# A stack of attention, recurrent and gated feed-forward token-mixing layers

A Trainium2 kernel in Tile, and a series of changes to it. Each change is traced through the code, then its result is given.

The kernel keeps the residual `HT` in SBUF and passes it through layers a, b, c and a again, and then through two pairs of `layer_mix` and `layer_ffn`. Weights arrive by DMA through `chunk`, in the order that `_tile_order` lists, and are split into high and low parts, so that `mm3` forms each product with three matmuls into one PSUM bank. In `layer_mix`, `units` yields costs of PE work, and the `Flow` clock emits queued steps (`rope`, `scores`, `turn`, `values`) when they fall due. PE's order is therefore the order of the trace, under `manual_schedule`; the other engines follow recorded dependences and the slots of each tag. `values` writes the attention outputs into the `M` tiles, which `post_norm` projects through `by_parts` into `Y`.

## The inputs

The reference program's inputs, by name, type and shape:

~~~text
x: float32 [1, 256, 1024]
meta: float32 [16, 1024]
norm_gain: float32 [4, 1024]
a_w_in: float32 [2, 1024, 2560]
a_q_gain: float32 [2, 64]
a_k_gain: float32 [2, 64]
a_sinks: float32 [2, 16]
a_w_out: float32 [2, 1024, 1024]
b_w_in: float32 [1, 1024, 8208]
b_conv_w: float32 [1, 4, 2048]
b_conv_b: float32 [1, 2048]
b_gate_bias: float32 [1, 16]
b_h_gain: float32 [1, 2048]
b_w_out: float32 [1, 2048, 1024]
c_w_in: float32 [1, 1024, 4096]
c_gamma: float32 [4, 1024]
c_o_gain: float32 [1, 1024]
c_w_out: float32 [1, 1024, 1024]
positions_2: int32 [1, 256]
w_in_2: float32 [2, 1024, 2660]
b_forget_2: float32 [2, 4]
g_mla_q_2: float32 [2, 192]
w_mla_q_up_2: float32 [2, 192, 384]
g_mla_kv_2: float32 [2, 128]
w_mla_kv_up_2: float32 [2, 128, 512]
w_out_2: float32 [2, 1024, 1024]
g_pre_mix_2: float32 [2, 1024]
g_post_mix_2: float32 [2, 1024]
w_gate_2: float32 [2, 1024, 2816]
w_up_2: float32 [2, 1024, 2816]
w_down_2: float32 [2, 2816, 1024]
g_pre_ffn_2: float32 [2, 1024]
g_post_ffn_2: float32 [2, 1024]
~~~

## The kernel

This version passes the check below. Parts that the changes do not touch are left out, as marked.

~~~python
from contextlib import ExitStack
import numpy as np
import concourse.bass as bass
import concourse.tile as tile
from concourse import mybir
from concourse._compat import with_exitstack
F32 = mybir.dt.float32
F32R = mybir.dt.float32r
BF = mybir.dt.bfloat16
I32 = mybir.dt.int32
U8 = mybir.dt.uint8
AF = mybir.ActivationFunctionType
ALU = mybir.AluOpType
AX = mybir.AxisListType.X
P = 128
DM = 1024
KD = DM // P
NM = 16
S = 256
T = NM + S
EPS = 1e-6
NEG = -1e30
NFF = 22
LATE = 7
MT = "f"
D_LQ, D_LK, D_FG, D_FT = 1, 2, 3, 4
D_QT, D_VT, D_SC, D_ST, D_PT, D_VA, GAP, START = 1.5, 1.5, 2, 1, 3, 1.5, 4, 12
CH = (4, 0)
MORE = (3,)
HOLD = 3
BANKS = ("mm", "s", "mm", "s", "mm", "t", "g")
THETA = 10000.0
WB = 4
WR = 5
PB = {"mm": 3, "s": 2, "t": 1, "g": 1, "a": 1}
BLOCKS = ((0, 16), (16, 144), (144, 272))
MT = "fi"
def _tile_order():
    seq = []
    for i in range(4):
        if i in (0, 3):
            seq += [(f"a{i}", KD, 2)] * 10 + [(f"ao{i}", 4, 4)] * 4
        elif i == 1:
            seq += [("bg", KD, 1)] + [("b", KD, 2)] * 32 + [("bo", 14, 1)] * 8 + [("bo", 2, 8)]
        else:
            seq += [("c", KD, 2)] * 16 + [("co", 4, 4)] * 2 + [("co", 2, 8)] * 2
    for l in range(2):
        seq += [(f"i{l}", KD, 2)] * 5 + [(f"up{l}", 0, 0)] + [(f"i{l}", KD, 2)] * 5 + [(f"i{l}", KD, 1)]
        seq += [(f"o{l}", 6, 2)] * 4 + [(f"o{l}", 2, 8)] + [(f"f{l}", KD, 2)] * NFF
        seq += [(f"d{l}", 11, 1)] * 16
    return seq
UPC = 2 * 512 + 768
def _cols(kt, nt):
    return kt * nt * P if kt else UPC
def _wtotal():
    return sum(P * _cols(kt, nt) for _, kt, nt in _tile_order())
class Cols:
    def __init__(self):
        self.n = 0
        self.at = {}
        self.size = {}
    def add(self, name, n):
        self.at[name] = self.n
        self.size[name] = n
        self.n += n
        return self
SM = Cols()
# ... lines 68 to 71 left out
CS = Cols()
# ... lines 73 to 76 left out
CB = Cols()
# ... lines 78 to 82 left out
    def put(name, a):
        if name in CB.at:
            cb[:, CB.at[name]:CB.at[name] + a.shape[1]] = a
        else:
            c[:, CS.at[name]:CS.at[name] + a.shape[1]] = a
# ... lines 88 to 163 left out
def kernel_body(ctx: ExitStack, tc: tile.TileContext, xt: bass.AP, pos: bass.AP, small: bass.AP,
# ... lines 165 to 168 left out
    V = nc.vector
    G = nc.gpsimd
    PE = nc.tensor
    cp = ctx.enter_context(tc.tile_pool(name="cp", bufs=1))
    wp = ctx.enter_context(tc.tile_pool(name="wp", bufs=3))
    dp = ctx.enter_context(tc.tile_pool(name="dp", bufs=2, space=bass.MemoryType.DRAM))
    pmx = ctx.enter_context(tc.tile_pool(name="pmx", bufs=1, space=bass.MemoryType.PSUM))
    sm = cp.tile([P, SM.n], F32, name="sm")
    nc.sync.dma_start(sm, small)
    HT = cp.tile([P, KD, T], F32, name="HT")
    for k in range(0, KD, 2):
        nc.sync.dma_start(HT[:, k:k + 2, :], xt[:, k:k + 2, :])
    def smc(name, i, n=1):
        o = SM.at[name] + i
        return sm[:, o:o + n]
    ones = cp.tile([P, P], F32, name="ones")
    V.memset(ones, 1.0)
    mid = cp.tile([P, 4], F32, name="mid")
    G.memset(mid, 0.0)
    G.memset(mid[:, 1:2], 1.0)
    K = {}
    def load_consts(names, name):
        o, n = CS.at[names[0]], sum(CS.size[x] for x in names)
        t = cp.tile([P, n], F32, name=name)
# ... lines 193 to 196 left out
    def load_masks(names, name):
        o, n = CB.at[names[0]], sum(CB.size[x] for x in names)
        t = cp.tile([P, n // 2], I32, name=name)
        nc.sync.dma_start(t, cstb[:, o // 2:(o + n) // 2])
        for x in names:
            K[x] = t.bitcast(BF)[:, CB.at[x] - o:CB.at[x] - o + CB.size[x]]
    def first_consts():
        if "ident" not in K:
            load_consts(("ident", "blk", "permH", "E", "cosA", "sinA", "sel0", "inv", "sgnH", "sgnM", "selM", "selN"),
                        "ce")
    def load_cmask():
        t = cp.tile([P, 2 * T], I32, name="cmask")
        nc.sync.dma_start(t, cstm)
        K["cmask"] = t.bitcast(U8)
    seq = order or _tile_order()
    state = {"i": 0, "off": 0, "n": 0}
    SUB = 8
    def POOL(tag, n):
        return tag[0] == "a" and n >= 3 or tag[0] == "i" and n >= 3 or tag[:2] == "up" or tag[0] == "f" and n == 2
    class Chunk:
        def __init__(self, kt, n):
            self.kt = kt
            self.parts = []
        def hi(self, b):
            return self.parts[b // SUB][0][:, (b % SUB) * P:(b % SUB + 1) * P]
        def lo(self, b):
            return self.parts[b // SUB][1][:, (b % SUB) * P:(b % SUB + 1) * P]
    def chunk(tag):
# ... lines 225 to 232 left out
        for c0 in range(0, n, SUB * P):
            c1 = min(n, c0 + SUB * P)
            raw = wp.tile([P, SUB * P], F32, name="wraw", bufs=WR)
# ... lines 236 to 238 left out
            hi = pool.tile([P, SUB * P], F32R, name=x + "hi", bufs=bufs)
            lo = pool.tile([P, SUB * P], F32R, name=x + "lo", bufs=bufs)
# ... lines 241 to 253 left out
    def mm3(ps, c, b, xh, xl, first, last):
        PE.matmul(ps, c.hi(b), xh, start=first, stop=False)
        PE.matmul(ps, c.hi(b), xl, start=False, stop=False)
        PE.matmul(ps, c.lo(b), xh, start=False, stop=last)
# ... lines 258 to 272 left out
    def mx(tag):
        return pmx.tile([P, 512], F32, name="p" + tag, bufs=PB[tag])
    NR = ((-0.703952253, 0.703952253 * 2.38924456), (-0.5 * (1 + 3.1e-7), 1.5 * (1 + 3.1e-7)))
# ... lines 276 to 282 left out
    def token_sums(ps, col, src, cuts):
        for b, c0 in enumerate(cuts):
            for i, t in enumerate(src):
                PE.matmul(ps[:, col + b:col + b + 1], t[:, c0:c0 + P], ones[:, 0:1], start=i == 0,
                          stop=i == len(src) - 1)
    def spread(ps, r, col, cuts):
        done = 0
        for b, c0 in enumerate(cuts):
            PE.matmul(ps[:, done:c0 + P], r[:, col + b:col + b + 1].to_broadcast([P, P]),
                      K["ident"][:, done - c0:], start=True, stop=True)
            done = c0 + P
    CUT_T, CUT_S = (0, 128, 144), (0, 128)
    XH = cp.tile([P, KD, T], F32R, name="XH")
    XL = cp.tile([P, KD, T], F32R, name="XL")
    def mview(wk, n, w):
        return (wk.tile([P, n, w], F32R, name="MH", bufs=1), wk.tile([P, n, w], F32R, name="ML", bufs=1))
    def sum_squares(ps, k, src, wk, n, late=False, cuts=None):
        sq = wk.tile([P, n if late else T], F32, name="nsq", bufs=KD if late else 3)
# ... lines 301 to 307 left out
        elif k == 0:
            acc["t"] = wk.tile([P, T], F32, name="nsa", bufs=1)
# ... lines 310 to 317 left out
    def keep_warm(src, n):
        ps = mx("s")
        for _ in range(n):
            PE.matmul(ps[:, :P], ones, src[:, :P], start=True, stop=True)
    def sum_late(ps, k, src, wk):
        sq = wk.tile([P, S], F32, name="nsl", bufs=4)
        acc["last"] = act(sq, src, AF.Square).ins
        if k == 0:
            acc["t"] = wk.tile([P, S], F32, name="nsb", bufs=1)
            acc["first"] = sq
        elif k < 5:
            G.tensor_tensor(acc["t"], sq, acc["first"] if k == 1 else acc["t"], op=ALU.add)
        elif k < KD - 1:
            acc[k] = sq
        else:
            token_sums(ps, 0, (acc["t"], acc[5], acc[6]), CUT_S)
            token_sums(ps, 2, (sq,), CUT_S)
            keep_warm(sq, 8)
    acc = {}
    ENG = {mybir.EngineType.DVE, mybir.EngineType.Activation}
    def norm_in(wk, g, gi, t0, upd=None, cuts=None):
# ... lines 339 to 341 left out
        def lo(k):
            acc["lo"] = V.scalar_tensor_tensor(XL[:, k, t0:], HT[:, k, t0:], smc(g, gi + k),
                                               XH[:, k, t0:].bitcast(F32), op0=ALU.mult, op1=ALU.subtract).ins
# ... lines 345 to 360 left out
        if cuts:
            R = wk.tile([P, T], F32, name="R", bufs=1)
            rs = wk.tile([P, 3, len(cuts)], F32, name="rtok", bufs=1)
# ... lines 364 to 369 left out
        Vv = wk.tile([P, T], F32, name="Vv", bufs=1)
        V.tensor_scalar(Vv[:, t0:], ps, 1.0 / DM, EPS, op0=ALU.mult, op1=ALU.add)
        R = wk.tile([P, T], F32, name="R", bufs=1)
        tmp = wk.tile([P, T], F32, name="rt", bufs=1)
        rsqrt(R[:, t0:], tmp[:, t0:], Vv[:, t0:])
        return R, Vv
    def silu2(wk, dst, ps, R, name):
        n = ps.shape[1]
        zr = wk.tile([P, T], F32, name=name + "r", bufs=2)
        V.tensor_mul(zr[:, :n], ps, R)
        th = wk.tile([P, T], F32, name=name + "t", bufs=2)
        act(th[:, :n], zr[:, :n], AF.Tanh, scale=0.5)
        V.scalar_tensor_tensor(dst, th[:, :n], 1.0, zr[:, :n], op0=ALU.add, op1=ALU.mult)
    def split_scaled(M, k, sl, src, c):
        hi, lo = M[0][:, k, sl], M[1][:, k, sl]
        act(hi, src, AF.Copy, scale=c)
        V.scalar_tensor_tensor(lo, src, c, hi.bitcast(F32), op0=ALU.mult, op1=ALU.subtract)
    def layer_a(i, j):
# ... lines 388 to 390 left out
        with tc.tile_pool(name=f"A{i}", bufs=2, reuse_waits="tile") as wk:
            R, Vv = norm_in(wk, "ng", 8 * i, 0)
            eV = wk.tile([P, T], F32, name="eV", bufs=1)
            V.tensor_scalar(eV, Vv, EPS, None, op0=ALU.mult)
            OS = wk.tile([P, 8, T], F32, name="OS", bufs=1)
            early[:] = ["mm", "mm", "mm", "s", "s"]
            M = mview(wk, 8, T)
            sc = [0]
            for hf in range(2):
# ... lines 400 to 405 left out
                sq = wk.tile([P, T], F32, name="sq")
                act(sq, psk, AF.Square)
                kg = wk.tile([P, T], F32, name="kg", bufs=1)
# ... lines 409 to 411 left out
                qq = wk.tile([P, T], F32, name="qq", bufs=1)
                V.scalar_tensor_tensor(qq, pss[:, :T], 1.0 / 64, eV, op0=ALU.mult, op1=ALU.add)
                rk = wk.tile([P, T], F32, name="rk", bufs=1)
                tmp = wk.tile([P, T], F32, name="rt", bufs=1)
# ... lines 416 to 419 left out
                a = wk.tile([P, T], F32, name="ra")
                b = wk.tile([P, T], F32, name="rb")
                V.tensor_mul(a, kg, K["cosA"])
                V.tensor_mul(b, pr[:, :T], K["sinA"])
                kp = wk.tile([P, 2, T], F32, name="kp")
# ... lines 425 to 428 left out
                vr = wk.tile([P, T], F32, name="vr", bufs=1)
                V.tensor_mul(vr, psv, R)
                vt = wk.tile([P, 3, P], F32, name="vt")
# ... lines 432 to 436 left out
                qp = wk.tile([P, 4, T], F32, name="qp")
                qq = wk.tile([P, T], F32, name="qq8", bufs=1)
                for n in range(4):
# ... lines 440 to 442 left out
                    sq = wk.tile([P, T], F32, name="sq")
                    act(sq[:, q0:], psq, AF.Square)
                    qg = wk.tile([P, T], F32, name="qg")
# ... lines 446 to 452 left out
                    a = wk.tile([P, T], F32, name="ra")
                    b = wk.tile([P, T], F32, name="rb")
# ... lines 455 to 457 left out
                rq = wk.tile([P, T], F32, name="rq", bufs=1)
                tmp = wk.tile([P, T], F32, name="rt", bufs=1)
                rsqrt(rq[:8, q0:], tmp[:8, q0:], qq[:8, q0:])
                rqT = wk.tile([P, 3, 8], F32, name="rqT")
# ... lines 462 to 469 left out
                if not last:
# ... lines 471 to 474 left out
                    s3 = wk.tile([P, 8, NM], F32, name="s3", bufs=1)
# ... lines 476 to 479 left out
                    st = wk.tile([P, 4, 8], F32, name="st", bufs=1)
# ... lines 481 to 496 left out
                    pT0 = wk.tile([P, P], F32, name="pT0", bufs=1)
# ... lines 498 to 503 left out
                for bq in (1, 2):
# ... lines 505 to 509 left out
                    pT = wk.tile([P, 2, 2, 4, P], F32, name="pT", bufs=1)
                    for n in range(4):
# ... lines 512 to 516 left out
                        st = wk.tile([P, 8], F32, name="sta", bufs=3)
# ... lines 518 to 525 left out
                        p_ = wk.tile([P, 2, 256], F32, name="p_", bufs=3)
# ... lines 527 to 552 left out
            for n in range(8):
# ... lines 554 to 556 left out
                zs = wk.tile([P, T], F32, name="zs", bufs=4)
# ... lines 558 to 560 left out
            w_out(f"ao{i}", ((4, 4), (4, 4)), M, q0)
    def by_parts(tag, parts, M, q0, q1, take):
        k0 = 0
        for x, (kt, nt) in enumerate(parts):
            for n in range(KD):
                if n % nt == 0:
                    c = chunk(tag)
                assert c.kt == kt
                take(x, n, proj(c, n % nt, M, q0, q1, k0))
                yield
            k0 += kt
    def add_out(q0):
        def take(x, n, ps):
            V.tensor_add(HT[:, n, q0:], HT[:, n, q0:], ps)
        return take
    def w_out(tag, parts, M, q0):
        for _ in by_parts(tag, parts, M, q0, T, add_out(q0)):
            pass
    def layer_b():
        with tc.tile_pool(name="B", bufs=2, reuse_waits="tile") as wk:
            R, _ = norm_in(wk, "ng", 8, 0, cuts=CUT_T)
            M = mview(wk, 16, T)
# ... lines 583 to 588 left out
            gt = wk.tile([P, T], F32, name="gt", bufs=1)
# ... lines 590 to 592 left out
            ab = wk.tile([P, T], F32, name="ab", bufs=1)
            V.tensor_scalar(ab[0:8], fx, -1.0, None, op0=ALU.mult)
            lf = wk.tile([P, T], F32, name="lf", bufs=1)
# ... lines 596 to 600 left out
            aa = wk.tile([P, T], F32, name="aa", bufs=1)
            zz = wk.tile([P, T], F32, name="zz", bufs=1)
# ... lines 603 to 606 left out
            mm_ = wk.tile([P, 2, T], F32, name="mm_", bufs=1)
# ... lines 608 to 612 left out
            dr = dp.tile([8, 2, T], F32, name="drb")
# ... lines 614 to 617 left out
            bT = wk.tile([P, 3, 8], F32, name="bT", bufs=1)
            nc.scalar.copy(bT[:NM, 0, :], pt[:NM, 0:8])
            nc.scalar.copy(bT[:, 1:3, :], pt[:, 8:24].rearrange("p (a b) -> p a b", a=2))
            SC = 0.25 * 128.0 ** -0.5
            for h in range(8):
                nb = wk.tile([P, 2, T], F32, name="nb")
                nc.gpsimd.dma_start(nb, dr[h:h + 1].to_broadcast([P, 2, T]))
                c0_ = wk.tile([P, T], F32, name="c0", bufs=1)
                c1_ = wk.tile([P, S], F32, name="c1", bufs=1)
                c2_ = wk.tile([P, P], F32, name="c2", bufs=1)
# ... lines 628 to 637 left out
                for n in range(2):
                    ps = proj(c, n, (XH, XL), 0, T)
                    raw = wk.tile([P, T + 3], F32, name="cv")
                    G.memset(raw[:, 0:3], 0.0)
                    V.tensor_mul(raw[:, 3:], ps, R)
                    ac = wk.tile([P, T], F32, name="ac", bufs=1)
# ... lines 644 to 648 left out
                    th = wk.tile([P, T], F32, name="th")
                    act(th, ac, AF.Tanh, scale=0.5)
                    r = wk.tile([P, T], F32, name=f"qk{n}")
# ... lines 652 to 655 left out
                vt = wk.tile([P, 3, 2, P], F32, name="vt")
                for n in range(2):
                    ps = proj(c, n, (XH, XL), 0, T)
                    vr = wk.tile([P, T], F32, name="vr", bufs=1)
# ... lines 660 to 673 left out
                def contract(ps, l0, l1, l2):
                    PE.matmul(ps[:, :T], l0, c0_[:NM], start=True, stop=False)
                    PE.matmul(ps[:, 16:T], l1, c1_, start=False, stop=False)
                    PE.matmul(ps[:, 144:T], l2, c2_, start=False, stop=True)
                cs = wk.tile([P, T], F32, name="cs", bufs=1)
# ... lines 679 to 685 left out
                dd = wk.tile([P, T], F32, name="dd", bufs=1)
# ... lines 687 to 691 left out
                n2 = wk.tile([P, 2, T], F32, name="n2")
                sq = wk.tile([P, 2, T], F32, name="sq", bufs=1)
                for n in range(2):
# ... lines 695 to 697 left out
                    og = wk.tile([P, T], F32, name="og")
# ... lines 699 to 706 left out
                rs = wk.tile([P, T], F32, name="rs", bufs=1)
                tmp = wk.tile([P, T], F32, name="rt", bufs=1)
                rsqrt(rs, tmp, dd)
                c = chunk("b")
                for n in range(2):
                    ps = proj(c, n, (XH, XL), 0, T)
                    zs = wk.tile([P, T], F32, name="zs")
# ... lines 714 to 718 left out
    def layer_c():
        with tc.tile_pool(name="C", bufs=2, reuse_waits="tile") as wk:
            R, _ = norm_in(wk, "ng", 16, 0, cuts=CUT_T)
            M = mview(wk, 8, T)
            early[:] = ["mm", "mm", "mm", "s", "s"]
            gm = smc("gam", 0, 32).rearrange("p (t g) -> p t g", g=4)
            lbt = wk.tile([P, 8, 8], F32, name="lbt", bufs=1)
# ... lines 726 to 736 left out
            cc = wk.tile([P, 3, 8], F32, name="cc", bufs=1)
# ... lines 738 to 758 left out
            def make(h):
                s = dict(h=h)
                def q_(ps):
                    s["q2"] = wk.tile([P, T], F32, name="q2", bufs=4)
                    silu2(wk, s["q2"], ps, R, "q")
                def f_(ps):
                    fr = wk.tile([P, T], F32, name="fr")
                    V.tensor_mul(fr, ps, R)
                    act(fr, fr, AF.Tanh, scale=0.5)
                    tot = wk.tile([P, T], F32, name="tot", bufs=4)
                    V.tensor_scalar(tot, fr, cc[:, 1, h:h + 1], cc[:, 0, h:h + 1], op0=ALU.mult, op1=ALU.add)
                    ks = wk.tile([P, T], F32, name="ks", bufs=4)
                    V.tensor_scalar(ks, fr, cc[:, 2, h:h + 1], cc[:, 1, h:h + 1], op0=ALU.mult, op1=ALU.add)
                    PT = wk.tile([P, 400], F32, name="PT", bufs=4)
                    G.memset(PT[:, 0:T], 0.0)
                    qp = wk.tile([P, T], F32, name="qp", bufs=4)
                    G.tensor_tensor(qp, s["q2"], tot, op=ALU.mult)
                    s.update(tv=tot, ks=ks, PT=PT, qp=qp)
                def v_(ps):
                    vr = wk.tile([P, T], F32, name="vr")
                    V.tensor_mul(vr, ps, R)
                    def turn():
                        vt = wk.tile([P, 3, P], F32, name="vt", bufs=4)
# ... lines 782 to 788 left out
                def z_(ps):
                    s["zs"] = wk.tile([P, T], F32, name="zs", bufs=4)
                    silu2(wk, s["zs"], ps, R, "z")
                return s, [steps_of(u) for u in (q_, f_, v_, z_)]
            def level(s, l):
# ... lines 794 to 815 left out
                tn = wk.tile([P, T // 2], F32, name=f"tn{l % 2}", bufs=4)
                V.tensor_tensor(tn[:, :nt], tvv[:, :, 0], tvv[:, :, 1], op=ALU.mult)
                s["tv"] = tn[:, 1:] if l == 4 else tn
            def finish(hs):
                def across(s):
                    ks, qp, PT = s["ks"], s["qp"], s["PT"]
                    qx = wk.tile([P, P], F32, name="qx")
# ... lines 823 to 828 left out
                    pm = wk.tile([P, T], F32, name="pm")
# ... lines 830 to 832 left out
                def values(s):
# ... lines 834 to 838 left out
                    sq = wk.tile([P, T], F32, name="sq")
                    act(sq, po[:, :T], AF.Square)
                    o2 = wk.tile([P, T], F32, name="o2", bufs=4)
# ... lines 842 to 844 left out
                def sums():
                    rs = wk.tile([P, 3, 6], F32, name="rs")
# ... lines 847 to 853 left out
                def out(s):
                    pr = mx("g")
                    spread(pr, *s["rs"], CUT_T)
                    V.tensor_mul(s["o2"], s["o2"], pr[:, :T])
                    split_scaled(M, s["h"], slice(0, T), s["o2"], 0.25)
# ... lines 859 to 864 left out
            def output():
                for x, _ in enumerate(by_parts("co", ((4, 4), (2, 8), (2, 8)), M, 0, T, add_out(0))):
                    if x < KD or x % 2:
                        yield
# ... lines 869 to 895 left out
    for n in ("cosH", "sinH", "cosM", "cosK", "sinM"):
        rt[n] = cp.tile([P, S], F32, name=n)
    def rope_tables(wk):
        pi_ = wk.tile([P, S], I32, name="pi")
        nc.gpsimd.dma_start(pi_, pos.to_broadcast([P, S]))
        ang = wk.tile([P, S], F32, name="ang")
        G.tensor_copy(ang, pi_)
        G.tensor_scalar(ang, ang, K["inv"], None, op0=ALU.mult)
        ah = wk.tile([P, S], F32R, name="ah")
        G.tensor_copy(ah, ang)
        G.tensor_tensor(ang, ang, ah.bitcast(F32), op=ALU.subtract)
        tr = wk.tile([P, S], F32, name="tr")
        G.memset(tr, 0.0)
        pr = wk.tile([P, S], F32, name="pr")
        nf = wk.tile([P, S], F32, name="nf")
        MAGIC = 1.5 * 2.0 ** 23
        def frac(x):
            G.tensor_scalar(nf, x, MAGIC, -MAGIC, op0=ALU.add, op1=ALU.add)
            G.tensor_tensor(x, x, nf, op=ALU.subtract)
# ... lines 915 to 946 left out
    Y = cp.tile([P, KD, S], F32, name="Y")
    RP = cp.tile([P, 3, 2], F32, name="RP")
    def post_norm(wk, tag, M, g, gi, down=False, step=None):
        pss = mx("a")[:, :S]
        if down:
            for n in range(KD):
                ps = mx("mm")[:, :S]
                for x in range(2):
                    c = chunk(tag)
                    for k in range(11):
                        mm3(ps, c, k, M[0][:, 11 * x + k, :], M[1][:, 11 * x + k, :], x + k == 0,
                            x == 1 and k == 10)
                sum_late(pss, n, ps, wk)
                nc.scalar.copy(Y[:, n], ps)
        else:
            def take(x, n, ps):
                if x == 0:
                    nc.scalar.copy(Y[:, n], ps)
                else:
                    V.tensor_add(Y[:, n], Y[:, n], ps)
                    sum_late(pss, n, Y[:, n], wk)
                step(x, n)
            for _ in by_parts(tag, ((6, 2), (2, 8)), M, 0, S, take):
                pass
        def begin():
            V.tensor_scalar(RP[:, 2], pss[:, :2], 1.0 / DM, EPS, op0=ALU.mult, op1=ALU.add)
            V.scalar_tensor_tensor(RP[:, 0], pss[:, 2:4], 1.0 / DM, RP[:, 2], op0=ALU.mult, op1=ALU.add)
            rsqrt(RP[:, 1], RP[:, 2], RP[:, 0])
            acc["rs"] = mx("g")[:, :S]
            spread(acc["rs"], RP[:, 1], 0, CUT_S)
        def tile_(k, eng):
            V.scalar_tensor_tensor(Y[:, k], Y[:, k], smc(g, gi + k), acc["rs"], op0=ALU.mult, op1=ALU.mult)
            eng.tensor_tensor(HT[:, k, NM:], HT[:, k, NM:], Y[:, k], op=ALU.add)
        return begin, tile_
    class Flow:
        def __init__(self, start):
            self.t = self.now = self.n = 0
            self.due = []
            self.start = start
            self.turn = 0
        def later(self, units, fn):
            self.n += 1
            self.due.append((max(self.now, self.start) + units, self.n, fn))
        def in_turn(self, units, gap, fn):
            at = max(max(self.now, self.start) + units, self.turn)
            self.turn = at + gap
            self.n += 1
            self.due.append((at, self.n, fn))
        def unit(self, w=1):
            self.t += w
            while self.due and min(self.due)[0] <= self.t:
                x = min(self.due)
                self.due.remove(x)
                self.now = x[0]
                x[2]()
            self.now = self.t
        def rest(self):
            while self.due:
                self.unit()
    def layer_mix(l, upd):
        tg = f"i{l}"
        X = (XH, XL)
        with tc.tile_pool(name=f"M{l}", bufs=2, reuse_waits="tile") as wk:
            acc["pool"] = wk
            Rf, _ = norm_in(wk, "gpm", 8 * l, NM, upd, CUT_S if upd else None)
            R = Rf[:, NM:]
            M = mview(wk, 8, S)
            if "causal" not in K:
                load_consts(("permM", "ones192", "dilN"), "cl")
                if "identb" not in K:
                    load_masks(("identb",), "cd")
                load_masks(("causal", "dil"), "cb")
            tiles = {"n": 0, "c": None}
            early[:] = ["mm", "mm", "mm", "s", "s", "t"]
            fl = Flow(START)
            def tile_(use):
                if tiles["n"] % 2 == 0:
                    tiles["c"] = chunk(tg)
                tiles["n"] += 1
                for ps in halves(tiles["c"], (tiles["n"] - 1) % 2, X, NM, T):
                    if ps is not None:
                        use(ps)
                    yield 1
            def together(uses):
                cs = [chunk(tg) for _ in range(len(uses) // 2)]
                tiles["n"] = len(uses)
                ps = [mx(early.pop(0))[:, :S] for _ in uses]
                for k in range(KD):
                    for x in range(len(uses)):
                        mm3(ps[x], cs[x // 2], x % 2 * KD + k, X[0][:, k, NM:], X[1][:, k, NM:], k == 0, k == KD - 1)
                    yield len(uses) / 4
                for f, p in zip(uses, ps):
                    f(p)
            def W(name, w=S, bufs=2):
                return wk.tile([P, w], F32, name=name, bufs=bufs)
            def rope(src, cos, sin, perm, dst=None):
                pr = mx("g")
                PE.matmul(pr[:, :S], perm, src, start=True, stop=True)
                a, b = W("ra"), W("rb")
                V.tensor_mul(a, src, cos)
                V.tensor_mul(b, pr[:, :S], sin)
                if dst is not None:
                    V.tensor_add(dst, a, b)
                return a, b
            zc, zx, zk = (W(n, bufs=1) for n in ("zc", "zx", "zk"))
            lat = {}
            def lat_norm(name, parts, n):
                pss = mx("g")
                for y, (t, o, _) in enumerate(parts):
                    sq = wk.tile([P, S if upd else T], F32, name="nsq", bufs=KD if upd else 3)[:, :S]
                    act(sq, t, AF.Square)
                    PE.matmul(pss[:, :S], o, sq, start=y == 0, stop=y == len(parts) - 1)
                qv = W("qv", bufs=1)
                V.tensor_scalar(qv, pss[:, :S], 1.0 / n, EPS, op0=ALU.mult, op1=ALU.add)
                rs = W("rs", bufs=1)
                tmp = W("rtm")
                rsqrt(rs, tmp, qv)
                res = []
                for y, (t, _, g) in enumerate(parts):
                    u = W("lu")
                    V.scalar_tensor_tensor(u, t, g, rs, op0=ALU.mult, op1=ALU.mult)
                    hi = wk.tile([P, S], F32R, name=f"lh{n}{y}", bufs=1)
                    lo = wk.tile([P, S], F32R, name=f"ll{n}{y}", bufs=1)
                    nc.scalar.copy(hi, u)
                    V.tensor_sub(lo, u, hi.bitcast(F32))
                    res.append((hi, lo))
                lat[name] = res
            fg = wk.tile([P, S], F32, name="fg", bufs=1)
            fe = wk.tile([P, S], F32, name="fe", bufs=1)
            fc = wk.tile([P, S], F32, name="fc", bufs=1)
            nb = wk.tile([P, 4, S], F32, name="nb", bufs=1)
            cumT = wk.tile([P, 2, 4], F32, name="cumT", bufs=1)
            def gates():
                f4, e4 = fg[96:100], fe[96:100]
                V.tensor_scalar(f4, zx[96:100], smc("bf", l)[96:100], None, op0=ALU.add)
                V.tensor_scalar(e4, f4, -1.0, None, op0=ALU.mult)
                V.tensor_tensor(e4, e4, f4, op=ALU.min)
                act(e4, e4, AF.Exp)
                act(e4, e4, AF.Ln, bias=1.0)
                V.scalar_tensor_tensor(f4, f4, 0.0, e4, op0=ALU.min, op1=ALU.subtract)
                V.memset(e4, 0.0)
                V.tensor_tensor_scan(fc[96:100], f4, e4, 0.0, op0=ALU.add, op1=ALU.add)
                V.tensor_scalar(f4, fc[96:100], -1.0, None, op0=ALU.mult)
                dr = dp.tile([4, S], F32, name="drf")
                nc.gpsimd.dma_start(dr, f4)
                for h in range(4):
                    nc.gpsimd.dma_start(nb[:, h], dr[h:h + 1].to_broadcast([P, S]))
            def gates_turn():
                pt = mx("t")
                for b in range(2):
                    PE.transpose(pt[:, 4 * b:4 * b + 4], fc[96:100, b * P:(b + 1) * P], K["ident"][96:100, 96:100])
                nc.scalar.copy(cumT, pt[:, :8].rearrange("p (a b) -> p a b", a=2))
            def latents(q_):
                uses = [lambda ps, t=t: V.tensor_mul(t, ps, R) for t in (zc, zx, zk)]
                yield from together(uses + [q_])
                fl.later(D_LQ, lambda: lat_norm("q", [(zc, ones, smc("gq", 2 * l)),
                                                      (zx, K["ones192"], smc("gq", 2 * l + 1))], 192))
                fl.later(D_LK, lambda: lat_norm("k", [(zk, ones, smc("gkv", l))], 128))
                fl.later(D_FG, gates)
                fl.later(D_FG + D_FT, gates_turn)
            def value(ps, scaled, then):
                vr = W("vr")
                if scaled:
                    V.tensor_mul(vr, ps, R)
                else:
                    nc.scalar.copy(vr, ps)
                def turn():
                    vt = wk.tile([P, 2, P], F32, name="vt", bufs=3)
                    pt = mx("t")
                    for y in range(2):
                        PE.transpose(pt[:, y * P:(y + 1) * P], vr[:, y * P:(y + 1) * P], K["ident"])
                    nc.scalar.copy(vt, pt[:, :S].rearrange("p (a b) -> p a b", a=2))
                    then(vt)
                fl.later(D_VT, turn)
            def attend(kind, mt, p, qf, vt):
                pts = [wk.tile([P, 2, S], F32, name="pT0"), wk.tile([P, 2, P], F32, name="pT1")]
                def scores(b):
                    nk = P * (b + 1)
                    ps = mx("s")
                    sv = ps[:, :2 * nk].rearrange("p (h k) -> p h k", h=2)
                    qf(sv, b, nk)
                    if kind == "dil" and b == 1:
                        PE.matmul(sv, K["identb"], K["dil"][:, None, :].to_broadcast([P, 2, S]), start=False,
                                  stop=True)
                    else:
                        PE.matmul(sv[:, :, b * P:nk], K["identb"], K["causal"][:, None, :].to_broadcast([P, 2, P]),
                                  start=False, stop=True)
                    st = wk.tile([P, 6], F32, name="st", bufs=3)
                    nm, dn, rd = (st[:, 2 * x:2 * x + 2] for x in range(3))
                    if kind == "fox":
                        sb = wk.tile([P, 2, S], F32, name="sb", bufs=1)
                        for x in range(2):
                            h = 2 * p + x
                            tb = W("tb")
                            G.tensor_scalar(tb[:, :nk], nb[:, h, :nk], cumT[:, b, h:h + 1], None, op0=ALU.add)
                            V.tensor_tensor(sb[:, x, :nk], sv[:, x], tb[:, :nk], op=ALU.add)
                        sv = sb[:, :, :nk]
                    V.tensor_reduce(nm, sv, axis=AX, op=ALU.max, negate=True)
                    p_ = wk.tile([P, 2, S], F32, name="p_")
                    for x in range(2):
                        if kind == "dil":
                            act(p_[:, x, :nk], sv[:, x], AF.Exp, bias=nm[:, x:x + 1])
                            V.scalar_tensor_tensor(p_[:, x, :nk], p_[:, x, :nk], 1.0,
                                                   K["dilN"][:, P * b:P * b + nk], op0=ALU.mult, op1=ALU.mult,
                                                   accum_out=dn[:, x:x + 1])
                        else:
                            act(p_[:, x, :nk], sv[:, x], AF.Exp, bias=nm[:, x:x + 1], accum_out=dn[:, x:x + 1])
                    V.reciprocal(rd, dn)
                    for x in range(2):
                        V.tensor_scalar(p_[:, x, :nk], p_[:, x, :nk], rd[:, x:x + 1], None, op0=ALU.mult)
                    fl.later(D_PT, lambda: turn(b, p_))
                    if b == 0:
                        fl.later(D_ST, lambda: scores(1))
                def turn(b, p_):
                    pt = mx("t")
# ... lines 1162 to 1167 left out
                    if b == 1:
                        nc.scalar.copy(pts[1], ptv[:, 1])
                        fl.later(D_VA, values)
                def values():
                    po = mx("a")
                    for x in range(2):
                        xs = slice(64 * x, 64 * x + 64)
                        PE.matmul(po[xs, :S], vt[:, 0, xs], pts[0][:, x], start=True, stop=False)
                    for x in range(2):
                        xs = slice(64 * x, 64 * x + 64)
                        PE.matmul(po[xs, P:S], vt[:, 1, xs], pts[1][:, x], start=False, stop=True)
                    hi, lo = M[0][:, mt, :], M[1][:, mt, :]
                    nc.scalar.copy(hi, po[:, :S])
                    V.tensor_sub(lo, po[:, :S], hi.bitcast(F32))
                return lambda: scores(0)
            def heads(kind, base, p):
                d = {}
                def q_(ps):
                    qr = W("qr", bufs=3)
                    V.scalar_tensor_tensor(qr, ps, 0.125, R, op0=ALU.mult, op1=ALU.mult)
                    if kind == "fox":
                        d["q"] = qr
                        return
                    d["q"] = W("q_", bufs=3)
                    fl.later(D_QT, lambda: rope(qr, rt["cosH"], rt["sinH"], K["permH"], d["q"]))
                def k_(ps):
                    kp = wk.tile([P, 2, S], F32, name="kp")
                    d["k"] = kp
                    G.memset(kp[64:128, 0, :], 0.0)
                    G.memset(kp[0:64, 1, :], 0.0)
                    if kind == "fox":
                        for x in range(2):
                            xs = slice(64 * x, 64 * x + 64)
                            V.tensor_mul(kp[xs, x, :], ps[xs], R[xs])
                        return
                    kr_ = W("krr")
                    V.tensor_mul(kr_, ps, R)
                    def turn():
                        a, b = rope(kr_, rt["cosH"], rt["sinH"], K["permH"])
                        for x in range(2):
                            xs = slice(64 * x, 64 * x + 64)
                            V.tensor_add(kp[xs, x, :], a[xs], b[xs])
                    fl.later(D_QT, turn)
                def qf(sv, b, nk):
                    PE.matmul(sv, d["q"][:, b * P:(b + 1) * P], d["k"][:, :, :nk], start=True, stop=False)
                if kind == "dil" and p == 0:
                    yield from latents(q_)
                else:
                    yield from tile_(q_)
                yield from tile_(k_)
                yield from tile_(lambda ps: value(ps, True, lambda vt: fl.in_turn(
                    D_SC, GAP, attend(kind, base + p, p, qf, vt))))
            def latent():
                kr = W("kr", bufs=1)
                rope(zx, rt["cosK"], rt["sinM"], K["permM"], kr)
                cu = chunk(f"up{l}")
                SCM = 96.0 ** -0.5
                ql, kl = Y[:, 0:4], Y[:, 4:8]
                cq, ck = lat["q"], lat["k"]
                for h in range(4):
                    ps = mx("mm")[:, :S]
                    for k in range(2):
                        mm3(ps, cu, 4 * k + h, cq[k][0], cq[k][1], k == 0, k == 1)
                    qs = W("qr", bufs=3)
                    act(qs, ps, AF.Copy, scale=SCM)
                    fl.later(D_QT, lambda qs=qs, h=h: rope(qs, rt["cosM"], rt["sinM"], K["permM"], ql[:, h]))
                    yield 0.5
                for h in range(4):
                    ps = mx("mm")[:, :S]
                    mm3(ps, cu, 8 + h, ck[0][0], ck[0][1], True, True)
                    V.tensor_add(kl[:, h], ps, kr)
                    yield 0.25
                for p in range(2):
                    ps = mx("mm")[:, :S]
                    mm3(ps, cu, 12 + p, ck[0][0], ck[0][1], True, True)
                    def qf(sv, b, nk, p=p):
                        for x in range(2):
                            PE.matmul(sv[:, x], ql[:, 2 * p + x, b * P:(b + 1) * P], kl[:, 2 * p + x, :nk], start=x == 0,
                                      stop=False)
                    value(ps, False, lambda vt, p=p, qf=qf: fl.in_turn(D_SC, GAP, attend("mla", 2 + p, p, qf, vt)))
                    yield 0.25
            def units():
                for p in range(2):
                    yield from heads("dil", 0, p)
                more = heads("fox", 4, 0)
                for _ in range(2):
                    yield next(more)
                yield from latent()
                yield from more
                yield from heads("fox", 4, 1)
                for p in range(2):
                    yield from heads("moba", 6, p)
            with tc.manual_schedule(engines={mybir.EngineType.PE}):
                for w in units():
                    fl.unit(w)
                def step(x, n):
                    if x == 0:
                        fl.unit(1.5)
                    if n == KD - 1:
                        fl.rest()
                return post_norm(wk, f"o{l}", M, "gqm", 8 * l, step=step)
    def layer_ffn(l, upd):
        X = (XH, XL)
        with tc.tile_pool(name=f"F{l}", bufs=2, reuse_waits="tile") as wk:
            acc["pool"] = wk
            Rf, _ = norm_in(wk, "gpf", 8 * l, NM, upd, CUT_S)
            R = Rf[:, NM:]
            M = mview(wk, NFF, S)
            for n in range(NFF):
                c = chunk(f"f{l}")
                psg = proj(c, 0, X, NM, T, tag=BANKS[2 * n % 7])
                psu = proj(c, 1, X, NM, T, tag=BANKS[(2 * n + 1) % 7])
                gs = wk.tile([P, S], F32, name="gs")
                silu2(wk, gs, psg, R, "g")
                V.tensor_mul(gs, gs, R)
                V.tensor_mul(gs, gs, psu)
                split_scaled(M, n, slice(0, S), gs, 0.5)
            return post_norm(wk, f"d{l}", M, "gqf", 8 * l, down=True)
    upd = None
    for st in stages:
        if st == 0:
            layer_a(0, 0)
        elif st == "r":
            first_consts()
            with tc.tile_pool(name="rope", bufs=1) as rp:
                rope_tables(rp)
                rope_finish()
        elif st == 1:
            with tc.tile_pool(name="rope", bufs=1, reuse_waits="tile") as rp:
# ... lines 1297 to 1316 left out
def _lay_out(a):
    f = {k: np.ascontiguousarray(v) for k, v in a.items()}
    r = np.arange
    def tiles(w, cols, nt):
        w = w[:, cols] if cols is not None else w
        k, n = w.shape
        kt, ntt = k // P, n // P
        w = w.reshape(kt, P, ntt, P)
        res = []
        for c in range(0, ntt, nt):
            res.append(np.ascontiguousarray(w[:, :, c:c + nt].transpose(1, 2, 0, 3)).reshape(-1))
        return res
    def by_parts(w, cut):
        res, k = [], 0
        for kt, nt in cut:
            res += tiles(w[k * P:(k + kt) * P], None, nt)
            k += kt
        return res
# ... lines 1335 to 1354 left out
    gate[:, 32:40] = bw[:, 4104:4112]
    parts["bg"] = tiles(gate, None, 1)
    bcol = []
    for h in range(8):
        bcol += [r(128 * h, 128 * h + 128), 1024 + r(128 * h, 128 * h + 128), 2048 + r(256 * h, 256 * h + 256),
                 4112 + r(256 * h, 256 * h + 256), 6160 + r(256 * h, 256 * h + 256)]
    parts["b"] = tiles(bw, np.concatenate(bcol), 2)
    parts["bo"] = by_parts(f["b_w_out"][0], ((14, 1), (2, 8)))
    ctil = [(h, s) for h in range(6) for s in range(4)]
    ctil += [(h, s) for h in (6, 7) for s in range(3)] + [(6, 3), (7, 3)]
    ccol = np.concatenate([1024 * s + r(128 * h, 128 * h + 128) for h, s in ctil])
    parts["c"] = tiles(f["c_w_in"][0], ccol, 2)
    parts["co"] = by_parts(f["c_w_out"][0], ((4, 4), (2, 8), (2, 8)))
    for l in range(2):
        w = f["w_in_2"][l]
        x = np.zeros((DM, P), np.float32)
        x[:, 0:64] = w[:, 1540 + 128:1540 + 192]
        x[:, 64:96] = w[:, 1860:1892]
        x[:, 96:100] = w[:, 1536:1540]
        cols = [w[:, 1540:1668], x, w[:, 1732:1860]]
        for base in (1892, 768, 0):
            for p in range(2):
                for s in range(3):
                    o = base + 256 * s + 128 * p
                    cols.append(w[:, o:o + 128])
        parts[f"i{l}"] = tiles(np.concatenate(cols, 1), None, 2)
        qu = np.zeros((2, P, 4, P), np.float32)
        wq = f["w_mla_q_up_2"][l].reshape(192, 4, 96)
        qu[0, :, :, :96] = wq[:128]
        qu[1, :64, :, :96] = wq[128:]
        wk = f["w_mla_kv_up_2"][l].reshape(P, 4, 128)
        ku = np.zeros((P, 4, P), np.float32)
        ku[:, :, :64] = wk[:, :, :64]
        vu = np.ascontiguousarray(wk[:, :, 64:])
        parts[f"up{l}"] = [np.concatenate([qu.transpose(1, 0, 2, 3).reshape(P, 1024), ku.reshape(P, 512),
                                           vu.reshape(P, 256)], 1).reshape(-1)]
        parts[f"o{l}"] = by_parts(f["w_out_2"][l].reshape(4, 256, DM)[[3, 2, 1, 0]].reshape(DM, DM), ((6, 2), (2, 8)))
        gu = np.stack([f["w_gate_2"][l].reshape(DM, NFF, P), f["w_up_2"][l].reshape(DM, NFF, P)], 2)
        parts[f"f{l}"] = tiles(gu.reshape(DM, 2 * NFF * P), None, 2)
        d = f["w_down_2"][l].reshape(2, 11, P, KD, P)
        parts[f"d{l}"] = [np.ascontiguousarray(d[x, :, :, n].transpose(1, 0, 2)).reshape(-1)
                          for n in range(KD) for x in range(2)]
    use = {k: 0 for k in parts}
    flat = []
    for tag, _, _ in _tile_order():
        flat.append(parts[tag][use[tag]])
        use[tag] += 1
    wts = np.concatenate(flat)
    xt = np.concatenate([f["meta"], f["x"][0]], 0).T.reshape(KD, P, T).transpose(1, 0, 2)
    s = np.zeros((P, SM.n), np.float32)
    def put(name, v):
        s[:, SM.at[name]:SM.at[name] + v.shape[1]] = v
    def feat(v):
        return v.reshape(-1, P).T
    put("ng", feat(f["norm_gain"]))
    put("gpm", feat(f["g_pre_mix_2"]))
# ... lines 1411 to 1415 left out
    hord = np.array([8 * hf + 4 * x + n for hf in range(2) for n in range(4) for x in range(2)])
    put("sink", np.broadcast_to(f["a_sinks"][:, hord].reshape(1, 32), (P, 32)))
    put("convw", feat(f["b_conv_w"][0]))
    put("convb", feat(f["b_conv_b"][0]))
# ... lines 1420 to 1423 left out
    put("hg", feat(f["b_h_gain"][0]))
    put("gam", f["c_gamma"].reshape(4, KD, P).transpose(2, 1, 0).reshape(P, 32))
    put("og", feat(f["c_o_gain"][0]))
    bf = np.zeros((P, 2), np.float32)
# ... lines 1428 to 1437 left out
_OUT_SHAPE = (P, KD, S)
def kernel(**inputs):
# ... lines 1440 to 1446 left out
    for name in ("xt", "pos", "small", "cst", "cstb", "cstm", "wts"):
        a = np.ascontiguousarray(laid[name])
        arrays[f"in_{name}_dram"] = a
        args.append(nc.dram_tensor(f"in_{name}_dram", a.shape, _mybir.dt.from_np(a.dtype), kind="ExternalInput").ap())
    args.append(nc.dram_tensor("out_0_dram", _OUT_SHAPE, _mybir.dt.float32, kind="ExternalOutput").ap())
# ... lines 1452 to 1457 left out
~~~

## The check

Each version is built for the chip and then run in the instruction-level simulator with its race detector on. The run must end, and the outputs must be finite and agree with the reference within bounds. A version can fail by a data race (a PSUM bank conflict among them), a semaphore race, a deadlock, NaN or inf, wrong values, a read of memory that it has not written, or a refusal by the build. The simulator fills memory that was never written with NaN and refuses most reads of bytes that still belong to an earlier tile. Tile gives a tile its slot at its first write; tiles of one tag take their slots in the order in which the code first writes them, while other ready work may be reordered; a deadlock over slots is found when the kernel is built.

## Change 1, to the kernel above

~~~diff
--- before.py
+++ after.py
@@ -1071,13 +1071,11 @@
                     V.tensor_sub(lo, u, hi.bitcast(F32))
                     res.append((hi, lo))
                 lat[name] = res
-            fg = wk.tile([P, S], F32, name="fg", bufs=1)
-            fe = wk.tile([P, S], F32, name="fe", bufs=1)
             fc = wk.tile([P, S], F32, name="fc", bufs=1)
             nb = wk.tile([P, 4, S], F32, name="nb", bufs=1)
             cumT = wk.tile([P, 2, 4], F32, name="cumT", bufs=1)
             def gates():
-                f4, e4 = fg[96:100], fe[96:100]
+                f4, e4 = W("lu")[96:100], W("rtm")[96:100]
                 V.tensor_scalar(f4, zx[96:100], smc("bf", l)[96:100], None, op0=ALU.add)
                 V.tensor_scalar(e4, f4, -1.0, None, op0=ALU.mult)
                 V.tensor_tensor(e4, e4, f4, op=ALU.min)
~~~

The change drops the dedicated tiles `fg` and `fe`, and `gates` takes its scratch rows `f4` and `e4` from the two-slot tags `lu` and `rtm` that `lat_norm` uses. Two things are to be checked: whether every earlier `lu` and `rtm` tile can be released before `gates` first writes its own, and whether `f4` keeps its slot until the DMA into `dr` has read it.

`W` gives `lu` and `rtm` two slots each. The delays `D_LQ, D_LK, D_FG, D_FT = 1, 2, 3, 4` call `lat_norm` for `q`, `lat_norm` for `k` and `gates` in that order. They take `lu` tiles 1 and 2, then 3, then 4, and `rtm` tiles 1, 2 and 3. An earlier `lu` tile is read only by `nc.scalar.copy(hi, u)` and `V.tensor_sub(lo, u, hi.bitcast(F32))`; an `rtm` tile is passed only to `rsqrt(rs, tmp, qv)`. `hi` and `lo` have a tag for each part, so those readers need nothing from `gates`. PE first needs `gates` for the transposes of `gates_turn`, after every `pss` matmul of `lat_norm`. Both scratch slots come free.

The last reader of `f4` is `nc.gpsimd.dma_start(dr, f4)`. A slot is released only after all recorded accessors of its tile, a DMA included, and no later printed line of the layer takes `lu`. Rows 96 to 99 of `f4` and `e4` are written before each read, and `memset` refills `e4` ahead of the scan. The DMA reads the negated sums.

Verdict: it passes the check.

Result: the version passed the check.

## Change 2, to the kernel above

~~~diff
--- before.py
+++ after.py
@@ -22,9 +22,9 @@
 NEG = -1e30
 NFF = 22
 LATE = 7
-MT = "f"
-D_LQ, D_LK, D_FG, D_FT = 1, 2, 3, 4
-D_QT, D_VT, D_SC, D_ST, D_PT, D_VA, GAP, START = 1.5, 1.5, 2, 1, 3, 1.5, 4, 12
+MT = "fi"
+D_LQ, D_LK, D_FG, D_FT = 7, 9, 3, 6
+D_QT, D_VT, D_SC, D_ST, D_PT, D_VA, GAP, START = 1.5, 1.5, 2, 1, 3, 1.5, 4, 13
 CH = (4, 0)
 MORE = (3,)
 HOLD = 3
@@ -45,7 +45,7 @@
         else:
             seq += [("c", KD, 2)] * 16 + [("co", 4, 4)] * 2 + [("co", 2, 8)] * 2
     for l in range(2):
-        seq += [(f"i{l}", KD, 2)] * 5 + [(f"up{l}", 0, 0)] + [(f"i{l}", KD, 2)] * 5 + [(f"i{l}", KD, 1)]
+        seq += [(f"i{l}", KD, 2)] * 8 + [(f"up{l}", 0, 0)] + [(f"i{l}", KD, 2)] * 2 + [(f"i{l}", KD, 1)]
         seq += [(f"o{l}", 6, 2)] * 4 + [(f"o{l}", 2, 8)] + [(f"f{l}", KD, 2)] * NFF
         seq += [(f"d{l}", 11, 1)] * 16
     return seq
@@ -1249,14 +1249,14 @@
             def units():
                 for p in range(2):
                     yield from heads("dil", 0, p)
-                more = heads("fox", 4, 0)
+                for p in range(2):
+                    yield from heads("fox", 4, p)
+                more = heads("moba", 6, 0)
                 for _ in range(2):
                     yield next(more)
                 yield from latent()
                 yield from more
-                yield from heads("fox", 4, 1)
-                for p in range(2):
-                    yield from heads("moba", 6, p)
+                yield from heads("moba", 6, 1)
             with tc.manual_schedule(engines={mybir.EngineType.PE}):
                 for w in units():
                     fl.unit(w)
~~~

The change runs both fox pairs before `latent`, moves the `up` chunk behind eight input chunks, and alters `START` and the latent and gate delays. Two things are to be checked: whether `_tile_order` lists the chunks in the order in which `units` requests them, and whether `values` has written `M` tiles 0 to 5 before the six-tile part of `post_norm` reads them.

`together` projects four tiles from two chunks, the two dil pairs take five more tiles, both fox pairs six, and moba 0's `q_` one. That is 16 tiles and eight chunks before `chunk(f"up{l}")`. `_tile_order` lists eight `i` entries before `up`, so the two orders agree.

`attend` gets `base + p` for dil (0, 1) and fox (4, 5), and `2 + p` for mla, so `M` tile 3 belongs to mla 1. On the `Flow` clock a tile costs 2 units, as `together` charges 8 for four. `latent` begins at 32, and mla 0's `value`, at 35, leads to a start at 35 + 1.5 + 2 = 38.5. `GAP` 4 puts mla 1 at 42.5, and its `values` at 42.5 + 1 + 3 + 1.5 = 48. `units` ends at 35.5 + 5 × 2 = 45.5.

The first `proj` of `by_parts` follows, with `kt` 6 and `k0` 0; `fl.unit(1.5)` in `step` comes only after it. PE's fixed order puts these matmuls before the write of tile 3, so they read bytes of `MH` that the layer has not written.

Verdict: it reads memory that it has not written, or goes out of bounds.

Result: the version read memory that it had not written, or went out of bounds.

~~~text
RuntimeError: Attempt to read data for sbuf tensor MH_9722 (id: 1323) accessed memory that's potentially conflicting with
  - MH_5622 (line 298, id: 769)
  - OS_8066 (line 395, id: 1102)
~~~

## Change 3, to the kernel above

~~~diff
--- before.py
+++ after.py
@@ -22,9 +22,9 @@
 NEG = -1e30
 NFF = 22
 LATE = 7
-MT = "f"
-D_LQ, D_LK, D_FG, D_FT = 1, 2, 3, 4
-D_QT, D_VT, D_SC, D_ST, D_PT, D_VA, GAP, START = 1.5, 1.5, 2, 1, 3, 1.5, 4, 12
+MT = "fi"
+D_LQ, D_LK, D_FG, D_FT = 7, 9, 3, 6
+D_QT, D_VT, D_SC, D_ST, D_PT, D_VA, GAP, START = 1.5, 1.5, 2, 1, 3, 1.5, 4, 13
 CH = (4, 0)
 MORE = (3,)
 HOLD = 3
@@ -45,8 +45,8 @@
         else:
             seq += [("c", KD, 2)] * 16 + [("co", 4, 4)] * 2 + [("co", 2, 8)] * 2
     for l in range(2):
-        seq += [(f"i{l}", KD, 2)] * 5 + [(f"up{l}", 0, 0)] + [(f"i{l}", KD, 2)] * 5 + [(f"i{l}", KD, 1)]
-        seq += [(f"o{l}", 6, 2)] * 4 + [(f"o{l}", 2, 8)] + [(f"f{l}", KD, 2)] * NFF
+        seq += [(f"i{l}", KD, 2)] * 8 + [(f"up{l}", 0, 0)] + [(f"i{l}", KD, 2)] * 2 + [(f"i{l}", KD, 1)]
+        seq += [(f"o{l}", 4, 4)] * 2 + [(f"o{l}", 2, 8)] * 2 + [(f"f{l}", KD, 2)] * NFF
         seq += [(f"d{l}", 11, 1)] * 16
     return seq
 UPC = 2 * 512 + 768
@@ -964,9 +964,10 @@
                     nc.scalar.copy(Y[:, n], ps)
                 else:
                     V.tensor_add(Y[:, n], Y[:, n], ps)
+                if x == 2:
                     sum_late(pss, n, Y[:, n], wk)
                 step(x, n)
-            for _ in by_parts(tag, ((6, 2), (2, 8)), M, 0, S, take):
+            for _ in by_parts(tag, ((4, 4), (2, 8), (2, 8)), M, 0, S, take):
                 pass
         def begin():
             V.tensor_scalar(RP[:, 2], pss[:, :2], 1.0 / DM, EPS, op0=ALU.mult, op1=ALU.add)
@@ -1000,9 +1001,6 @@
                 self.now = x[0]
                 x[2]()
             self.now = self.t
-        def rest(self):
-            while self.due:
-                self.unit()
     def layer_mix(l, upd):
         tg = f"i{l}"
         X = (XH, XL)
@@ -1017,6 +1015,7 @@
                     load_masks(("identb",), "cd")
                 load_masks(("causal", "dil"), "cb")
             tiles = {"n": 0, "c": None}
+            done = set()
             early[:] = ["mm", "mm", "mm", "s", "s", "t"]
             fl = Flow(START)
             def tile_(use):
@@ -1179,6 +1178,7 @@
                     hi, lo = M[0][:, mt, :], M[1][:, mt, :]
                     nc.scalar.copy(hi, po[:, :S])
                     V.tensor_sub(lo, po[:, :S], hi.bitcast(F32))
+                    done.add(mt)
                 return lambda: scores(0)
             def heads(kind, base, p):
                 d = {}
@@ -1244,27 +1244,29 @@
                         for x in range(2):
                             PE.matmul(sv[:, x], ql[:, 2 * p + x, b * P:(b + 1) * P], kl[:, 2 * p + x, :nk], start=x == 0,
                                       stop=False)
-                    value(ps, False, lambda vt, p=p, qf=qf: fl.in_turn(D_SC, GAP, attend("mla", 2 + p, p, qf, vt)))
+                    value(ps, False, lambda vt, p=p, qf=qf: fl.in_turn(D_SC, GAP, attend("mla", 4 + p, p, qf, vt)))
                     yield 0.25
             def units():
                 for p in range(2):
                     yield from heads("dil", 0, p)
-                more = heads("fox", 4, 0)
+                for p in range(2):
+                    yield from heads("fox", 2, p)
+                more = heads("moba", 6, 0)
                 for _ in range(2):
                     yield next(more)
                 yield from latent()
                 yield from more
-                yield from heads("fox", 4, 1)
-                for p in range(2):
-                    yield from heads("moba", 6, p)
+                yield from heads("moba", 6, 1)
             with tc.manual_schedule(engines={mybir.EngineType.PE}):
                 for w in units():
                     fl.unit(w)
+                while not done.issuperset(range(4)):
+                    fl.unit(0.5)
                 def step(x, n):
-                    if x == 0:
-                        fl.unit(1.5)
-                    if n == KD - 1:
-                        fl.rest()
+                    if x < 2:
+                        fl.unit(1 - x / 2)
+                    while n == KD - 1 and not done.issuperset(range(4, (6, 8, 8)[x])):
+                        fl.unit(0.5)
                 return post_norm(wk, f"o{l}", M, "gqm", 8 * l, step=step)
     def layer_ffn(l, upd):
         X = (XH, XL)
@@ -1388,7 +1390,7 @@
         vu = np.ascontiguousarray(wk[:, :, 64:])
         parts[f"up{l}"] = [np.concatenate([qu.transpose(1, 0, 2, 3).reshape(P, 1024), ku.reshape(P, 512),
                                            vu.reshape(P, 256)], 1).reshape(-1)]
-        parts[f"o{l}"] = by_parts(f["w_out_2"][l].reshape(4, 256, DM)[[3, 2, 1, 0]].reshape(DM, DM), ((6, 2), (2, 8)))
+        parts[f"o{l}"] = by_parts(f["w_out_2"][l].reshape(4, 256, DM)[[3, 1, 2, 0]].reshape(DM, DM), ((4, 4), (2, 8), (2, 8)))
         gu = np.stack([f["w_gate_2"][l].reshape(DM, NFF, P), f["w_up_2"][l].reshape(DM, NFF, P)], 2)
         parts[f"f{l}"] = tiles(gu.reshape(DM, 2 * NFF * P), None, 2)
         d = f["w_down_2"][l].reshape(2, 11, P, KD, P)
~~~

The change runs fox before `latent`, swaps their `M` tiles and weight rows, splits the output projection into three parts, and replaces `rest` with waits on `done`. Two things are to be checked: whether `values` writes each part's `M` tiles before that part's matmuls read them, and whether every `scores` read of `ql` and `kl` precedes the overwrite of `Y` in `take`.

`attend` gets `M` tiles 0 and 1 for dil, 2 and 3 for fox, 4 and 5 for mla (`4 + p`), 6 and 7 for moba. `values` emits both writes and then calls `done.add(mt)`. `while not done.issuperset(range(4)):` stands before `post_norm`, whose first part reads tiles 0 to 3. At `n == KD - 1`, `step` drives the clock until `range(4, 6)`, then `range(4, 8)`, is in `done`; the next part's `proj` comes after that. `[3, 1, 2, 0]` swaps the weight rows of fox and mla as the tiles were swapped. Every read of `M` follows its write.

`ql, kl = Y[:, 0:4], Y[:, 4:8]` are read by mla's `qf` in `scores`. A tile costs 2 units, so `latent` begins at 16 × 2 = 32 and mla 0's `value` comes at 35. Its attention starts at 35 + 1.5 + 2 = 38.5, mla 1's `GAP` 4 later at 42.5, with `scores(1)` at 43.5. `units` ends at 45.5, and `take` copies into `Y` only after that, ordered behind the recorded reads.

Verdict: it passes the check.

Result: the version passed the check.
